# A change to a kernel

A Trainium2 kernel in raw Bass. Each change is traced through the code before it is run; then its result is given, and at the end why.

## The inputs

From the reference program:

~~~python
D_MODEL = 1024
BATCH = 1
SEQ = 256
DEPTH = 2
CHUNK = 64
Q_BLOCK = 128
MLA_HEADS = 8
MLA_NOPE = 64
MLA_ROPE = 32
MLA_V = 64
Q_LORA = 384
KV_LORA = 256
ROPE_THETA = 10000.0
SB_HEADS = 8
SB_DIM = 64
C_HEADS = 16
C_DIM = 64
LEFT_CHUNKS = 8
BAND = (LEFT_CHUNKS + 1) * CHUNK
REL_CLIP = 256
D_FF = -(-8 * D_MODEL // (3 * 256)) * 256
EVEN_IN = Q_LORA + KV_LORA + MLA_ROPE + 3 * SB_HEADS * SB_DIM
MIX_EVEN = MLA_HEADS * MLA_V + SB_HEADS * SB_DIM
MIX_ODD = C_HEADS * C_DIM
N_EVEN = (DEPTH + 1) // 2
N_ODD = DEPTH // 2
RMS_EPS = 1e-6
DEPTH_2 = 1
HEAD_DIM = 64
W_BR = D_MODEL // 2
N_BRANCH = 3
H_A = W_BR // HEAD_DIM
MOBA_BLOCK = 256
MOBA_TOPK = 3
MOBA_QCHUNK = 32
DIL_PAIRS = ((128, 1), (512, 4), (2048, 16))
N_DIL = len(DIL_PAIRS)
H_B = W_BR // HEAD_DIM
DIL_QCHUNK = 64
H_C = W_BR // HEAD_DIM
KV_C = 2
SWA_WINDOW = 128
N_BUCKETS = 32
REL_MAX_DIST = 2048
H_TOT = H_A + N_DIL * H_B + H_C
OFF_A = 0
OFF_B = H_A
OFF_C = H_A + N_DIL * H_B
EPS = 1e-6
def setup_inputs(seed=0):
    out = dict(first_inputs(seed))
    for name, value in second_inputs(seed + 1).items():
        if name != "x":
            out[name + "_2"] = value
    return out
def setup_inputs(seed=0):
    import zlib
    import numpy as np
    out = dict(_drawn_inputs(seed))
    spreads = {}
    factors = {'ev_g_cq': 8.0,
     'ev_g_ckv': 6.355,
     'od_rel_bias': 4.66,
     'ln_g_2': 8.0,
     'qk_g_2': 8.0,
     'sinks_2': 189.834,
     'rel_bias_2': 2.863}
    for name, (base, spread) in spreads.items():
        noise = np.random.default_rng([zlib.crc32(name.encode()), seed]).standard_normal(out[name].shape)
        drawn = base * np.exp(spread * noise) if base else spread * noise
        out[name] = __import__('jax').numpy.asarray(drawn.astype(out[name].dtype))
    for name, factor in factors.items():
        out[name] = (out[name] * factor).astype(out[name].dtype)
    return out
~~~

## The kernel

This version passes the check below. Parts that the changes do not touch are left out, as marked.

~~~python
import math
from contextlib import ExitStack
import numpy as np
import concourse.bass as bass
from concourse import mybir
P = 128
TB = 2
S = TB * P
D = 1024
KT = D // P
FF = 2816
FT = 256
# ... lines 13 to 15 left out
HD = 64
# ... lines 17 to 22 left out
STICK_TOP = 30.0 * HD ** 0.5
# ... lines 24 to 37 left out
        self.bank = 0
# ... lines 39 to 43 left out
def build_program(nc, x, w_in0, w_uq, w_ukv, w_out0, w_qkv, rel_band, w_out1, w_gate, w_up, w_down, g_final,
# ... lines 45 to 52 left out
    with ctx:
        def sb(name, shape, dt=f32):
            return ctx.enter_context(nc.sbuf_tensor(name, shape, dt))
        def sem(name):
            return ctx.enter_context(nc.semaphore(name))
        h = sb("h", [P, TB, D])
        uT_hi = sb("uT_hi", [P, KT, S], f32r)
        uT_lo = sb("uT_lo", [P, KT, S], f32r)
        oT_hi = sb("oT_hi", [P, KT, S], f32r)
        oT_lo = sb("oT_lo", [P, KT, S], f32r)
# ... lines 63 to 69 left out
        prT = sb("prT", [P, 2, 2, 384])
# ... lines 71 to 73 left out
        ident = sb("ident", [P, P])
# ... lines 75 to 124 left out
        acc = [ctx.enter_context(nc.psum_tensor(f"acc{i}", [P, 512], f32)) for i in range(4)]
        pair_ps = ctx.enter_context(nc.psum_tensor("pair_ps", [P, 2, 512], f32))
        turn_ps = ctx.enter_context(nc.psum_tensor("turn_ps", [P, 2, 512], f32))
        qkT_ps, out_ps = acc[2], acc[3][:, :]
        turn_banks = [turn_ps[:, 0, :], turn_ps[:, 1, :]]
        pair_banks = [pair_ps[:, 0, :], pair_ps[:, 1, :]]
        acc_banks = [acc[0][:, :], acc[1][:, :]]
        stream_banks = {norm: pair_banks + ([acc[0][:, :], acc[2][:, :]] if norm in (FFN0, FFN1) else turn_banks)
# ... lines 133 to 135 left out
        side_banks = [acc[2][:, :], acc[3][:, :]]
        mla_banks = [pair_banks[0], pair_banks[1], side_banks[0], pair_banks[0], pair_banks[1],
                     turn_banks[0], turn_banks[1], turn_banks[0]]
        mla_probs = [logit[:, t, :, :] for t in range(3)] + [keeps[0]]
        def probs_of(kind, t):
# ... lines 141 to 148 stand in the diff
        first_full = sem("first_full")
        second_full = sem("second_full")
        first_hi = sem("first_hi")
# ... lines 152 to 162 left out
        turned = sem("turned")
# ... lines 164 to 178 left out
        logit_read = sem("logit_read")
# ... lines 180 to 183 left out
        prT_act = sem("prT_act")
        prT_dve = sem("prT_dve")
        normed = sem("normed")
        out_done = sem("out_done")
        out_hi = sem("out_hi")
        out_read = sem("out_read")
# ... lines 190 to 217 left out
        def since(e, s, v):
            if isinstance(v, int) and v <= 0:
                return
            e.wait_ge(s, v)
# ... lines 222 to 227 left out
        def _(sp):
# ... lines 229 to 271 left out
            def unit_in_halves(kt0):
                v = view(4, 512)
                for k0, full in ((0, (first_full, second_full)[n.slot]), (2, raw_full[n.slot])):
                    for i in range(2):
                        sp.dma_start(v[:, k0:k0 + 2, 256 * i:256 * i + 256],
                                     rows(w_in0, kt0 + k0, 2, bass.ds(672 + 512 * i, 256))).then_inc(full, 16)
# ... lines 278 to 321 left out
        def _(pool):
# ... lines 323 to 336 left out
            pool.dma_start(class_rows[:, P - 1:S - 1], thin[16:32, :]).then_inc(rel_stored, 16)
# ... lines 338 to 352 left out
            for g in range(2, 4):
                pool.wait_ge(unit_used, FFN_UNITS[1] + 2 + 7 * g)
                pool.dma_start(bias[:, g, :, 0:P], bass.AP(class_rows.tensor, 8 * (g - 2) * (S - 1),
                                                           [[1, P], [S - 1, 8], [1, P]])).then_inc(bias_full[g], 16)
# ... lines 357 to 374 left out
        def _(pe):
# ... lines 376 to 379 left out
            mm, transpose = nc.tensor.matmul, nc.tensor.transpose
# ... lines 381 to 416 left out
            def unit_in_halves(kt0, between=None):
                count = kt0 // 4 + 1
                for k0, ready in ((0, first_lo), (2, lo_done)):
# ... lines 420 to 423 left out
                    for blk in range(TB):
                        last = kt0 + k0 == 6
# ... lines 426 to 455 left out
            def turn(tile, nkt, banks):
                for k in range(nkt):
# ... lines 458 to 460 left out
                    if k % 2 or k == nkt - 1:
                        done.then_inc(turned, 1)
                        n.bank = n.bank + 1
            def turn_part(norm, blk, part):
                for kt in range(4 * part, 4 * part + 4):
                    c0 = (kt % 2) * S + blk * P
                    done = transpose(stream_banks[norm][kt // 2][:, c0:c0 + P], h[:, blk, P * kt:P * kt + P], ident[:, :])
                    if blk == 1 and kt % 2:
                        done.then_inc(turned, 1)
# ... lines 470 to 483 left out
            def closing_unit(kt0, ahead=0, norm=None):
# ... lines 485 to 515 left out
                n.fresh = n.bank
                n.bank = n.bank + 4
                n.h = added + 4
            def turn_tokens(t, bank):
                for i in range(4):
                    src = qkv[:, i // 2, i % 2, P * (t % 4):P * (t % 4) + P]
                    done = transpose(bank[:, P * i:P * i + P], src, ident[:, :])
                done.then_inc(qkT_done, 1)
                n.turn = n.turn + 1
            def turn_heads(tile, t, bank):
                for i in range(4):
                    done = transpose(bank[0:MLA_QK, P * i:P * i + P], tile[:, i % 2, 2 * t + i // 2, :], ident[:, :])
                done.then_inc(qkT_done, 1)
# ... lines 529 to 557 stand in the diff
                    c0 = P + HD * (t % 4 // 2)
                    return window_kvs[:, blk, c0:c0 + HD]
                return qkv[:, 2, blk, c0:c0 + HD]
            def values(kind, t, pair0):
# ... lines 562 to 569 stand in the diff
                        v = v_mla[:, blk, c0:c0 + HD] if kind == "mla" else value_columns(t, blk, c0)
                        if kind == "classes":
                            done = mm(bank[HD * j:HD * j + HD, P * blk:P * blk + P], v,
                                      prT[:, t % 2, j, P * blk:P * blk + P], start=True, stop=True, skip_group_check=True)
                            continue
                        done = mm(bank[HD * j:HD * j + HD, P * blk:S], v,
                                  prT[:, t % 2, j, S * blk:S * blk + S - P * blk],
                                  start=blk == 0, stop=blk == 1, skip_group_check=True)
                done.then_inc(out_done, 1)
            def turn_outputs(t, pair0, turn0, outs):
                pe.wait_ge(out_copied, pair0 + (t + 1) - 16)
                pe.wait_ge(out_read, pair0 + t)
# ... lines 582 to 599 left out
            def project_and_attend(widths, kind, qk, copied, outs=head_outs, closing=None, classes=False):
# ... lines 601 to 603 left out
                for width in widths:
                    for k0 in (0, 4):
                        def between(blk, s=s):
                            if s == 0 and blk == 1:
                                group_ready(qk, copied)
                                pe.wait_ge(out_read, pair0)
# ... lines 610 to 634 left out
            def halves(x_hi, x_lo, kts, width, first, last, between):
                def run(blk):
                    for step in between[blk]:
                        step()
                chunk_unit(x_hi, x_lo, kts, width, first, last, run)
            def chunk_of(width, *between):
                for i, k0 in enumerate((0, 4)):
                    halves(uT_hi, uT_lo, range(k0, k0 + 4), width, k0 == 0, k0 == 4, between[2 * i:2 * i + 2])
# ... lines 643 to 654 left out
            def band_mixer():
                pair0, turn0, copied = n.pair, n.turn, 2 * n.chunk
                def turned(t, after):
                    def run():
                        pe.wait_ge(acc_read, copied + after)
                        since(pe, qkT_read, turn0 + t)
                        turn_tokens(t, qkT_ps[:, :])
                    return run
                def logs(t):
                    return lambda: logits("band", t, pair0, turn0)
                def probs(t):
                    return lambda: turn_probs("band", t, pair0)
                def vals(t):
                    def run():
                        pe.wait_ge(acc_read, copied + (6 if t < 4 else 12))
                        values("band", t, pair0)
# ... lines 671 to 697 stand in the diff
                n.pair = pair0 + 8
                pe.wait_ge(out_read, n.pair)
                closing_unit(6, 3, FFN1)
            def first_mixer():
                def distances():
                    pe.wait_ge(tables, 32)
                    pe.wait_ge(gains_full, 32)
                    mm(acc[2][0:40, 0:REL], tabT[:, :], onehot[:, :], start=True, stop=True).then_inc(tab_done, 1)
                def stick_turns(t0, copied):
                    def run():
                        pe.wait_ge(acc_read, copied)
                        if t0 == 0:
                            pe.wait_ge(rel_ready, 1)
                        else:
                            pe.wait_ge(turned_lo, n.bank)
                        for j in range(2):
                            turn_tokens(t0 + j, side_banks[j])
                    return run
                def sb_logits(t):
                    return lambda: logits("sb", t, 0, 0)
                def sb_probs(t):
                    return lambda: turn_probs("sb", t, 0)
                def sb_values(t):
                    def run():
                        pe.wait_ge(acc_read, 10)
                        values("sb", t, 0)
                    return run
                def turn_cq():
# ... lines 726 to 728 left out
                def turn_ckv():
# ... lines 730 to 732 left out
                def turn_queries(t):
                    def run():
                        if t < 2:
                            pe.wait_ge(qk_ready, 1)
                            pe.wait_ge(logit_read, 4)
                        turn_mla(q_mla, t, t)
                    return run
# ... lines 740 to 748 left out
                def out_piece(i, blk, halves=(0, 1), first=False, last=False):
                    return output_piece(order[i], i, blk, halves, first, last)
                none = ()
# ... lines 752 to 768 stand in the diff
                pe.wait_ge(lo_done, n.unit + 1)
                pe.wait_ge(out_read, 4)
# ... lines 771 to 773 left out
                logits("mla", 0, 4, 8)
# ... lines 775 to 777 left out
                logits("mla", 1, 4, 8)
                out_piece(1, 0, (0,))
                turn_keys(3)
                logits("mla", 2, 4, 8)
# ... lines 782 to 788 left out
                pe.wait_ge(logit_read, 8)
# ... lines 790 to 792 left out
                pe.wait_ge(out_read, 6)
# ... lines 794 to 800 left out
                pe.wait_ge(out_read, 8)
# ... lines 802 to 862 left out
            for g in range(3):
                project_and_attend((512, 512, 512), ("last", "last", "classes")[g], g * 2 + 3, g * 6 + 36,
                                   classes=g > 0)
# ... lines 866 to 871 left out
            def turn_full():
                pe.wait_ge(logit_read, n.pair + 4)
# ... lines 874 to 878 left out
            for i in range(3):
                if i:
                    turn_branch(i, turn_banks)
                for half in range(2):
# ... lines 883 to 885 left out
                    if step == 1:
                        pe.wait_ge(out_read, n.pair)
                    pe.wait_ge(turned_lo, n.bank)
# ... lines 889 to 894 left out
            pe.wait_ge(turned_lo, n.bank)
# ... lines 896 to 901 left out
            pe.wait_ge(turned_lo, n.bank)
# ... lines 903 to 905 left out
        def _(act):
# ... lines 907 to 910 left out
            act.dma_start(ident[:, :], identity).then_inc(ident_full, 16)
# ... lines 912 to 920 left out
            def round_unit(ahead=2, width=UNIT):
# ... lines 922 to 924 left out
                activation(w_hi[:, slot, 0:width], w_raw[:, slot, 0:width], ACT.Copy).then_inc(hi_done, 1)
            def raw_target(n, ahead):
                return n.raw_base + ((n.raw_local + ahead) // RING + 1) * 32
            def slot_step(width=UNIT, ahead_exists=True):
                if ahead_exists:
                    round_unit(2, width)
                n.next_unit()
                n.raw_local += 1
# ... lines 933 to 936 left out
            def split_banks(dst, kt0, nkt, banks, norm=None):
                for k0 in range(0, nkt, 2):
                    m = min(2, nkt - k0)
                    act.wait_ge(turned, n.bank + 1)
# ... lines 941 to 950 left out
            def root_of(sums, ln, y, count):
                link(activation(ln, sums, ACT.Ln, bias=eps[:, 0:1], scale=1.0 / count))
                activation(y, ln, ACT.Exp, scale=-0.5).then_inc(root, 1)
# ... lines 954 to 994 left out
            def copy_pair(t):
                bank = qk_banks[t]
                act.wait_ge(qkT_done, n.turn + 1)
                activation(qkT[:, t, 0:S], bank[:, 0:S], ACT.Copy, scale=g_now[:, 0:1])
                activation(qkT[:, t, S:2 * S], bank[:, S:2 * S], ACT.Copy,
                           scale=g_now[:, 1:2]).then_inc(qkT_read, 1)
                n.turn = n.turn + 1
            def keep_odds(t):
                odds, keep = logit[:, t % 3, :, :], keeps[t % 2]
                act.wait_ge(logit_read, t + 1)
                link(activation(odds, odds, ACT.Exp, scale=HD ** -0.5))
                since(act, prob_done, t - 1)
                link(activation(keep, odds, ACT.Ln, bias=1.0))
                activation(keep, keep, ACT.Exp, scale=-1.0).then_inc(keep_done, 1)
            def exponentiate(kind, t, pair0, head0):
                act.wait_ge(max_done, pair0 + (t + 1) - 4)
                pr = probs_of(kind, t)
                for blk in range(TB):
                    cols = block_cols(kind, blk)
                    for j in range(2):
                        head = slice(2 * (t % 4) + j, 2 * (t % 4) + j + 1)
# ... lines 1016 to 1028 stand in the diff
                if 2 <= s:
                    copy_probs(s - 2, pair0, kind)
            def project(chunks, early=0):
# ... lines 1032 to 1042 left out
            def project_and_attend(chunks, kind, head0=0, gains=None, prefetch=(UNIT,) * 6, after={}, outs=head_outs, late=(),
                                   classes=False):
                pair0 = n.pair
                n.classes = classes
                def copy_outputs(t):
                    act.wait_ge(out_done, pair0 + (t + 1))
# ... lines 1049 to 1051 left out
                    activation(dst, src, ACT.Copy).then_inc(out_copied, 1)
# ... lines 1053 to 1083 left out
            def heads_copy(half):
                def run(blk):
                    dst = qkv[:, 0:2, blk, 256 * half:256 * half + 256]
                    copy_part(blk, [(dst, acc[blk][:, :].rearrange("p (i c) -> p i c", i=2), ACT.Copy,
                                     scale_of(blk))])
                return run
            def v_copy(blk):
                copy_part(blk, [(qkv[:, 2, blk, :], acc[blk][:, :], ACT.Copy, scale_of(blk))])
            def turned_copy(dst, bank):
                act.wait_ge(qkT_done, n.turn + 1)
                activation(dst, bank[0:dst.shape[0], :], ACT.Copy).then_inc(qkT_read, 1)
                n.turn = n.turn + 1
            def band_mixer():
                pair0 = n.pair
                def turned(t):
                    turned_copy(qkT[:, t % 4, :], qkT_ps[:, :])
# ... lines 1100 to 1108 stand in the diff
                copy(0)
                copy(1)
                slot_step()
                turned(0)
                slot_step()
# ... lines 1114 to 1124 stand in the diff
                v_copy(0)
# ... lines 1126 to 1154 stand in the diff
                v_copy(0)
# ... lines 1156 to 1171 stand in the diff
                def cq_copy(blk):
                    copy_part(blk, [(cq[:, blk, :], acc[blk][:, 0:384], ACT.Copy, scale_of(blk))])
                def ckv_copy(blk):
                    copy_part(blk, [(ckv[:, blk, :], acc[blk][:, 0:256], ACT.Copy, scale_of(blk)),
                                    (k_rot[:, blk, :], acc[blk][:, 256:288], ACT.Copy, scale_of(blk))])
                def uq_copy(i):
                    def run(blk):
                        copy_part(blk, [(q_mla[:, blk, 4 * i:4 * i + 4, :].rearrange("p n c -> p (n c)"),
                                         acc[blk][:, 0:384], ACT.Copy, scale_of(blk))])
                    return run
                def ukv_copy(i):
                    def run(blk):
                        src = acc[blk][:, :].rearrange("p (n c) -> p n c", c=128)
# ... lines 1185 to 1199 left out
                copy = heads_copy(0)
                copy(0)
                copy(1)
# ... lines 1203 to 1211 left out
                keep_odds(1)
                slot_step(1152)
# ... lines 1214 to 1223 stand in the diff
                ckv_copy(0)
                keep_odds(2)
# ... lines 1226 to 1231 left out
                split_banks(uT_hi, 0, 2, side_banks, CKV)
                v_copy(0)
                v_copy(1)
                act.wait_ge(rel_stored, 16 * 3)
                scaled_by(CQ)
# ... lines 1237 to 1263 stand in the diff
                mla_copy(4)
                slot_step()
                mla_copy(5)
                exponentiate("mla", 0, 4, 0)
# ... lines 1268 to 1284 stand in the diff
            def copy_qkv(i, banks=acc[0:2]):
                def done():
                    if i < 2:
                        since(act, qkT_done, n.turn)
                    else:
                        since(act, out_done, n.used)
                    copy_chunk(plain(lambda blk: qkv[:, i, blk, :], banks=banks))
                return done
            def head_norm(i):
                since(act, summed, n.sums)
# ... lines 1295 to 1321 left out
            def swiglu():
                n0, b0 = n.written, n.bank
                def gate(c):
# ... lines 1325 to 1330 left out
                    activation(hid_e, hid_e, ACT.Exp, scale=-1.0).then_inc(gate_exp, 1)
                def split_hidden(c, kt=0):
                    act.wait_ge(turned, b0 + c + 1)
# ... lines 1334 to 1358 left out
            def half_of(unit, half):
# ... lines 1360 to 1362 left out
                activation(w_hi[:, unit, c], w_raw[:, unit, c], ACT.Copy).then_inc(hi_done if half else first_hi, 1)
# ... lines 1364 to 1417 left out
            def sigmoid():
                act.wait_ge(acc_read, n.chunk * 2)
                link(activation(square[:, :, :], square[:, :, :], ACT.Ln, bias=1.0))
                activation(square[:, :, :], square[:, :, :], ACT.Exp, scale=-1.0).then_inc(gate_exp, 1)
# ... lines 1422 to 1431 left out
            def factors(i, lo, hi):
                def run():
                    act.wait_ge(comb_d, i + 1)
                    activation(comb[:, lo:hi, :, :], comb[:, lo:hi, :, :], ACT.Exp).then_inc(comb_a, 1)
                return run
            def gate_exponentials(step):
                since(act, swish_done, 3) if step == 0 else act.wait_ge(gated, step)
# ... lines 1439 to 1465 left out
        def _(dve):
# ... lines 1467 to 1474 left out
            def split_unit(ahead=2, width=UNIT):
                slot = (n.slot + ahead) % RING
                dve.wait_ge(hi_done, n.unit + (ahead + 1))
                v.tensor_tensor(w_lo[:, slot, 0:width], w_raw[:, slot, 0:width],
                                w_hi[:, slot, 0:width].bitcast(f32), ALU.subtract).then_inc(lo_done, 1)
            def slot_step(width=UNIT, ahead_exists=True):
                if ahead_exists:
                    split_unit(2, width)
                n.next_unit()
            def split_banks(hi, lo, kt0, nkt, banks, norm=None):
                for k0 in range(0, nkt, 2):
                    m = min(2, nkt - k0)
                    dve.wait_ge(turned_hi, n.bank + 1)
# ... lines 1488 to 1522 left out
            def add_quarter(i, unit=0):
# ... lines 1524 to 1530 left out
                v.tensor_tensor(h[:, blk, c], acc[2 * blk + half][:, :], h[:, blk, c], ALU.add).then_inc(h_ready, 1)
            def change_stream(norm):
# ... lines 1533 to 1539 left out
                split_banks(uT_hi, uT_lo, 4, 4, banks[2:], norm)
# ... lines 1541 to 1543 left out
            def maxima(kind, t, pair0, head0, bias_of):
                pr = probs_of(kind, t)
                dve.wait_ge(logit_done, pair0 + (t + 1))
                since(dve, prT_done, pair0 + max(t - 2, 0) if kind != "mla" else pair0)
                if kind == "classes":
                    class_maxima(t, pr[:, :, 0:S].rearrange("p j (b c) -> p j b c", b=TB), pair0, bias_of)
                    return
# ... lines 1551 to 1557 stand in the diff
                for blk in range(TB):
                    done = v.tensor_reduce(negmax8[:, blk, 2 * (t % 4):2 * (t % 4) + 2], pr[:, :, key_cols(blk)[0]],
                                           op=ALU.max, axis=AX.X, negate=True)
                done.then_inc(max_done, 1)
# ... lines 1562 to 1568 stand in the diff
                v.tensor_reduce(negmax8[:, :, 2 * t:2 * t + 2].rearrange("p b j -> p j b"), pr, op=ALU.max, axis=AX.X,
                                negate=True).then_inc(max_done, 1)
            def stick_odds(t):
                pr = logit[:, t % 3, :, :]
                dve.wait_ge(logit_done, t + 1)
# ... lines 1574 to 1580 stand in the diff
            def stick_left(t):
                dve.wait_ge(keep_done, t + 1)
                for blk in range(TB):
                    cols = key_cols(blk)[0]
                    width = cols.stop - cols.start
                    for j in range(2):
                        done = v.tensor_tensor_scan(sticks[t % 2][:, j, cols][:, ::-1], keeps[t % 2][:, j, cols][:, ::-1],
                                                    ones[:, 0:width], 1.0, ALU.mult, ALU.mult)
                link(done)
# ... lines 1590 to 1599 stand in the diff
                for blk in range(TB):
                    for j in range(2):
                        pr = probs_of(kind, t)[:, j, key_cols(blk)[0]]
                        done = v.tensor_scalar_mul(pr, pr, rtotal[:, t % 2, blk, j:j + 1])
                done.then_inc(normed, 1)
            def outputs(kind, t, pair0, kt0):
# ... lines 1606 to 1611 stand in the diff
                v.tensor_scalar_mul(heads[:, :, bass.ds(head0 + 2 * t, 2), :], o, 1.0).then_inc(out_read, 1)
                if t == 3:
# ... lines 1614 to 1622 left out
            def attention_step(kind, s, pair0, head0, bias_of):
                if s < 4:
                    maxima(kind, s, pair0, head0, bias_of)
                if 1 <= s < 5:
                    copy_probs(s - 1, pair0, kind)
            def band_mixer():
                pair0 = n.pair
                def table(t, cols):
                    return bias[:, 2 + t // 4, 2 * (t % 4):2 * (t % 4) + 2, back(cols)]
                def tops(t):
                    maxima("band", t, pair0, None, table)
# ... lines 1634 to 1642 stand in the diff
                tops(0)
                tops(1)
# ... lines 1645 to 1673 stand in the diff
                norm(6)
                slot_step()
                norm(7)
# ... lines 1677 to 1688 stand in the diff
                    if s >= early:
                        slot_step()
# ... lines 1691 to 1694 left out
            def project_and_attend(units, kind, head0=0, bias_of=None, done={}, prefetch=(UNIT,) * 6, after_unit={}, late=(), closing={}, last=True):
# ... lines 1696 to 1735 left out
            def first_mixer():
# ... lines 1737 to 1744 left out
                def query_turns():
                    dve.wait_ge(acc_read, 14)
                    x = q_mla[:, :, :, HD:MLA_QK]
# ... lines 1748 to 1752 left out
                v.tensor_tensor(rel_f, acc[2][0:40, 0:REL], dist_m, ALU.add).then_inc(rel_ready, 1)
                dve.wait_ge(rel_ready, 1)
                v.tensor_copy(thin, rel_f[:, P - 1:REL:2]).then_inc(thinned, 1)
                dve.wait_ge(consts, CONSTS)
# ... lines 1757 to 1778 stand in the diff
                stick_weights(3)
                split_banks(uT_hi, uT_lo, 0, 2, side_banks, CKV)
                slot_step(1152)
                latent_scales()
# ... lines 1783 to 1798 stand in the diff
                maxima("mla", 0, 4, 0, mask)
                maxima("mla", 1, 4, 0, mask)
# ... lines 1801 to 1816 stand in the diff
                n.pair = 8
                n.qk = 1
            def swiglu(norm):
                n0, b0, e0 = n.handed, n.bank, n.exps
                def gate(c):
                    dve.wait_ge(gate_exp, e0 + c + 1)
                    step_ps = turn_ps if isinstance(c, int) and c == 0 else pair_ps
# ... lines 1824 to 1831 left out
                def split_hidden(c, kt=0):
                    dve.wait_ge(turned_hi, b0 + c + 1)
                    lo, hi = [t[:, kt:kt + 2, :].rearrange("p k t -> p (k t)") for t in (oT_lo, oT_hi)]
                    v.tensor_tensor(lo, turn_ps[:, 0, :], hi.bitcast(f32), ALU.subtract).then_inc(turned_lo, 1)
# ... lines 1836 to 1905 left out
            def swish_gate(i):
                n.exps += 1
                dve.wait_ge(gate_exp, n.exps)
                v.tensor_tensor(swish[:, i, :, :], swish[:, i, :, :], square[:, :, :], ALU.mult)\
                    .then_inc(swish_done, 1)
            def window_keys():
# ... lines 1912 to 1920 left out
                scale = stat[:, 2, 0:4].rearrange("p (b n) -> p b n", b=TB)
# ... lines 1922 to 1996 left out
            for i in range(3):
                if i:
                    split_banks(oT_hi, oT_lo, 4 * (i % 2), 4, turn_banks)
                for half in range(2):
# ... lines 2001 to 2012 left out
                    dve.wait_ge(gate_exp, n.exps)
# ... lines 2014 to 2075 left out
~~~

## The check

Each version is built for the chip and then run in the instruction-level simulator with its race detector on. The run must end, and the outputs must be finite and agree with the reference within bounds. A version can fail by a data race, a semaphore race, a deadlock, NaN or inf, wrong values, a read of memory that it has not written, or a refusal by the build. The simulator fills memory that was never written with NaN and refuses most reads of bytes that still belong to an earlier tile.

## Change 1, to the kernel above

~~~diff
--- before.py
+++ after.py
@@ -141,8 +141,18 @@
             return mla_probs[t] if kind == "mla" else logit[:, t % 3, :, :]
         def branch_banks(i, half):
             return acc[2:4] if (i, half) != (0, 0) else acc[0:2]
+        def logit_tile(kind, t):
+            return turn_ps if kind in ("sb", "band") and t % 2 else pair_ps
+        def prob_tile(kind, t):
+            return pair_ps if (kind, t) == ("band", 5) else turn_ps
         def out_bank(kind, t):
-            return pair_banks[t % 2] if kind == "mla" or (kind == "band" and t > 3) else out_ps
+            if kind in ("sb", "band"):
+                return two_outs(t - t % 2)[:, S * (t % 2):S * (t % 2) + S]
+            return pair_banks[t % 2] if kind == "mla" else out_ps
+        def two_outs(t):
+            return acc[3][:, :] if t < 4 else pair_banks[t // 2 - 2]
+        copied_ahead = {"band": {3: 1, 5: 4, 7: 5}, "sb": {3: 2}}
+        read_ahead = {"band": {0: 2, 1: 4, 4: 6, 5: 7, 6: 8}, "sb": {0: 2, 2: 4}}
         x_loaded = [sem(f"x_loaded{i}") for i in range(TB)]
         ident_full = sem("ident_full")
         gains_full = sem("gains_full")
@@ -529,29 +539,39 @@
                 n.turn = n.turn + 1
             def logits(kind, t, pair0, turn0):
                 pe.wait_ge(qkT_read, turn0 + (t + 1))
-                since(pe, logit_read, pair0 + t)
+                if kind in copied_ahead:
+                    if t % 2 == 0:
+                        since(pe, logit_read, pair0 + t - 1)
+                    if t in copied_ahead[kind]:
+                        pe.wait_ge(prT_act, pair0 + copied_ahead[kind][t])
+                        pe.wait_ge(prT_dve, pair0 + copied_ahead[kind][t])
+                else:
+                    since(pe, logit_read, pair0 + t)
                 for j in range(2):
                     if kind == "mla":
                         q, k = [tile[0:MLA_QK, t, S * j:S * j + S] for tile in (qkT, kT_mla)]
                     else:
                         q, k = [qkT[HD * j:HD * j + HD, t % 4, S * i:S * i + S] for i in range(2)]
-                    mm(pair_ps[:, j, 0:128], q[:, 0:128], k[:, 0:128], start=True, stop=True)
+                    mm(logit_tile(kind, t)[:, j, 0:128], q[:, 0:128], k[:, 0:128], start=True, stop=True)
                     if kind == "classes":
-                        done = mm(pair_ps[:, j, 128:256], q[:, 128:256], k[:, 128:256], start=True, stop=True)
+                        done = mm(logit_tile(kind, t)[:, j, 128:256], q[:, 128:256], k[:, 128:256], start=True, stop=True)
                     else:
-                        done = mm(pair_ps[:, j, 128:384], q[:, 128:256], k, start=True, stop=True)
+                        done = mm(logit_tile(kind, t)[:, j, 128:384], q[:, 128:256], k, start=True, stop=True)
                 done.then_inc(logit_done, 1)
             def turn_probs(kind, t, pair0):
                 if kind == "mla" or kind == "band":
                     pe.wait_ge(normed, pair0 + (t + 1) - 4)
                 else:
                     pe.wait_ge(prob_done, pair0 + (t + 1))
-                since(pe, prT_act, pair0 + t)
-                since(pe, prT_dve, pair0 + t)
+                if kind in read_ahead and t in read_ahead[kind]:
+                    pe.wait_ge(logit_read, pair0 + read_ahead[kind][t])
+                else:
+                    since(pe, prT_act, pair0 + t)
+                    since(pe, prT_dve, pair0 + t)
                 for j in range(2):
                     for i in range(prob_width(kind) // P):
-                        done = transpose(turn_ps[:, j, P * i:P * i + P], probs_of(kind, t)[:, j, P * i:P * i + P],
-                                         ident[:, :])
+                        done = transpose(prob_tile(kind, t)[:, j, P * i:P * i + P],
+                                         probs_of(kind, t)[:, j, P * i:P * i + P], ident[:, :])
                 done.then_inc(prT_done, 1)
             def value_columns(t, blk, c0):
                 if n.window:
@@ -562,8 +582,10 @@
                 pe.wait_ge(prT_act, pair0 + (t + 1))
                 pe.wait_ge(prT_dve, pair0 + (t + 1))
                 bank = out_bank(kind, t)
-                if kind != "last" and kind != "classes":
-                    since(pe, out_read, pair0 + t if bank is out_ps else pair0 + t - 1)
+                if kind == "mla":
+                    since(pe, out_read, pair0 + t - 1)
+                elif kind in read_ahead and t < 4:
+                    since(pe, out_read, pair0 + t - t % 2)
                 for blk in range(TB):
                     for j in range(2):
                         c0 = P * (t % 4) + HD * j
@@ -671,27 +693,27 @@
                     return run
                 none = ()
                 chunk_of(512, none, none, none, none)
-                chunk_of(512, none, (turned(0, 2),), (turned(1, 2),), (logs(0),))
-                chunk_of(512, (logs(1),), (turned(2, 4),), (turned(3, 4), probs(0)), (logs(2),))
-                chunk_of(512, (logs(3), probs(1)), (vals(0),), (probs(2), vals(1)), (probs(3), vals(2)))
-                chunk_of(512, none, (turned(4, 8), vals(3)), (turned(5, 8),), (logs(4),))
-                chunk_of(512, (logs(5),), (turned(6, 10),), (turned(7, 10), probs(4)), (logs(6),))
-                logs(7)()
+                chunk_of(512, none, (turned(0, 2),), (turned(1, 2),), (logs(0), logs(1)))
+                chunk_of(512, none, (turned(2, 4),), (turned(3, 4), probs(0)), (logs(2), logs(3)))
+                chunk_of(512, none, (probs(1),), (vals(0), vals(1)), (probs(2),))
+                chunk_of(512, (probs(3),), (turned(4, 8),), (turned(5, 8),), (logs(4), logs(5), vals(2), vals(3)))
+                chunk_of(512, none, (turned(6, 10),), (turned(7, 10), probs(4)), (logs(6), logs(7)))
                 probs(5)()
                 pe.wait_ge(out_read, pair0 + 4)
                 pe.wait_ge(qkT_read, turn0 + 8)
                 pe.wait_ge(lo_done, n.unit + 1)
                 output_piece(0, 0, 1, first=True)
-                pe.wait_ge(logit_read, pair0 + 8)
+                pe.wait_ge(prT_act, pair0 + 6)
+                pe.wait_ge(prT_dve, pair0 + 6)
                 vals(4)()
+                vals(5)()
                 probs(6)()
                 output_piece(0, 0, 0, first=True).then_inc(unit_used, 1)
-                vals(5)()
                 probs(7)()
                 output_piece(2, 1, 0)
                 vals(6)()
+                vals(7)()
                 output_piece(2, 1, 1).then_inc(unit_used, 1)
-                vals(7)()
                 pe.wait_ge(out_read, pair0 + 6)
                 output_piece(4, 2, 0)
                 output_piece(4, 2, 1).then_inc(unit_used, 1)
@@ -752,17 +774,17 @@
                 unit_in_halves(0)
                 unit_in_halves(4, distances)
                 n.chunk = n.chunk + 1
-                chunk_of(384, none, (stick_turns(0, 2),), (sb_logits(0),), none)
-                chunk_of(512, (sb_logits(1),), none, (turn_cq,), (sb_probs(0),))
-                chunk_of(288, (sb_probs(1),), (stick_turns(2, 6),), none, (sb_logits(2),))
-                chunk_of(512, none, (sb_logits(3),), (turn_ckv,), none)
+                chunk_of(384, none, (stick_turns(0, 2),), (sb_logits(0), sb_logits(1)), none)
+                chunk_of(512, none, none, (turn_cq,), (sb_probs(0),))
+                chunk_of(288, (sb_probs(1),), (stick_turns(2, 6),), none, (sb_logits(2), sb_logits(3)))
+                chunk_of(512, none, none, (turn_ckv,), none)
                 pe.wait_ge(turned_lo, n.bank - 1)
-                halves(oT_hi, oT_lo, range(3), 384, True, True, (none, (sb_values(0),)))
-                halves(oT_hi, oT_lo, range(3), 384, True, True, ((sb_probs(2),), (sb_values(1),)))
+                halves(oT_hi, oT_lo, range(3), 384, True, True, (none, (sb_values(0), sb_values(1))))
+                halves(oT_hi, oT_lo, range(3), 384, True, True, ((sb_probs(2),), none))
                 pe.wait_ge(turned_lo, n.bank)
-                halves(uT_hi, uT_lo, range(2), 512, True, True, (none, (sb_probs(3), sb_values(2))))
+                halves(uT_hi, uT_lo, range(2), 512, True, True, ((sb_probs(3),), none))
                 halves(uT_hi, uT_lo, range(2), 512, True, True,
-                       (none, (turn_queries(0), turn_queries(1), sb_values(3))))
+                       ((sb_values(2), sb_values(3)), (turn_queries(0), turn_queries(1))))
                 turn_queries(2)()
                 turn_queries(3)()
                 turn_keys(0)
@@ -1016,13 +1038,17 @@
                         done = activation(pr[:, j, cols], pr[:, j, cols], ACT.Exp,
                                           bias=negmax8[:, blk, head], accum_out=total8[:, blk, head])
                 done.then_inc(prob_done, 1)
-            def copy_probs(t, pair0, kind=None):
+            def copy_probs(t, pair0, kind):
                 act.wait_ge(prT_done, pair0 + (t + 1))
                 width = prob_width(kind)
-                activation(prT[:, t % 2, 0, 0:width], turn_ps[:, 0, 0:width], ACT.Copy).then_inc(prT_act, 1)
+                activation(prT[:, t % 2, 0, 0:width], prob_tile(kind, t)[:, 0, 0:width], ACT.Copy).then_inc(prT_act, 1)
             def round_outputs(kind, t, pair0, kt0):
                 act.wait_ge(out_done, pair0 + (t + 1))
                 activation(oT_hi[:, kt0 + t, :], out_bank(kind, t)[:, 0:S], ACT.Copy).then_inc(out_hi, 1)
+            def round_two(kind, t, pair0, kt0):
+                act.wait_ge(out_done, pair0 + (t + 2))
+                activation(oT_hi[:, kt0 + t:kt0 + t + 2, :].rearrange("p k t -> p (k t)"), two_outs(t), ACT.Copy)\
+                    .then_inc(out_hi, 2)
             def attention_step(kind, s, pair0, head0):
                 if 1 <= s < 5:
                     exponentiate(kind, s - 1, pair0, head0)
@@ -1100,9 +1126,9 @@
                 def exps(t):
                     exponentiate("band", t, pair0, 0)
                 def probs(t):
-                    copy_probs(t, pair0)
+                    copy_probs(t, pair0, "band")
                 def outs(t):
-                    round_outputs("band", t, pair0, 0)
+                    round_two("band", t, pair0, 0)
                 slot_step()
                 slot_step()
                 copy = heads_copy(0)
@@ -1114,11 +1140,11 @@
                 turned(1)
                 copy = heads_copy(1)
                 copy(0)
+                exps(0)
                 copy(1)
-                exps(0)
-                slot_step()
+                slot_step()
+                exps(1)
                 turned(2)
-                exps(1)
                 slot_step()
                 turned(3)
                 probs(0)
@@ -1126,29 +1152,27 @@
                 exps(2)
                 v_copy(1)
                 slot_step()
+                exps(3)
                 probs(1)
+                slot_step()
+                copy = heads_copy(0)
                 outs(0)
-                exps(3)
-                slot_step()
+                copy(0)
                 probs(2)
-                outs(1)
-                copy = heads_copy(0)
-                copy(0)
+                copy(1)
                 probs(3)
-                outs(2)
-                copy(1)
                 slot_step()
                 turned(4)
-                outs(3)
                 slot_step()
                 turned(5)
                 copy = heads_copy(1)
                 copy(0)
+                exps(4)
+                outs(2)
                 copy(1)
-                exps(4)
-                slot_step()
+                slot_step()
+                exps(5)
                 turned(6)
-                exps(5)
                 slot_step()
                 turned(7)
                 probs(4)
@@ -1156,16 +1180,14 @@
                 exps(6)
                 v_copy(1)
                 probs(5)
-                slot_step()
                 exps(7)
+                slot_step()
                 outs(4)
                 probs(6)
                 slot_step()
-                outs(5)
                 probs(7)
+                slot_step()
                 outs(6)
-                slot_step()
-                outs(7)
                 n.pair = pair0 + 8
                 slot_step()
             def first_mixer():
@@ -1214,10 +1236,10 @@
                 split_banks(oT_hi, 0, 3, side_banks, CQ)
                 copy = heads_copy(1)
                 copy(0)
-                copy_probs(0, 0)
+                copy_probs(0, 0, "sb")
                 copy(1)
                 slot_step()
-                copy_probs(1, 0)
+                copy_probs(1, 0, "sb")
                 for t in range(2, 4):
                     turned_copy(qkT[:, t, :], side_banks[t - 2])
                 slot_step()
@@ -1237,27 +1259,25 @@
                 slot_step(1024)
                 copy = uq_copy(0)
                 copy(0)
-                round_outputs("sb", 0, 0, 4)
                 copy(1)
                 slot_step(1024)
-                copy_probs(2, 0)
+                round_two("sb", 0, 0, 4)
+                copy_probs(2, 0, "sb")
                 copy = uq_copy(1)
                 copy(0)
-                round_outputs("sb", 1, 0, 4)
                 copy(1)
                 n.norm = CKV
                 slot_step()
+                copy_probs(3, 0, "sb")
                 copy = ukv_copy(0)
                 copy(0)
-                copy_probs(3, 0)
-                round_outputs("sb", 2, 0, 4)
                 copy(1)
                 slot_step()
+                round_two("sb", 2, 0, 4)
                 copy = ukv_copy(1)
                 copy(0)
                 mla_copy(0)
                 mla_copy(1)
-                round_outputs("sb", 3, 0, 4)
                 mla_copy(2)
                 copy(1)
                 mla_copy(3)
@@ -1268,17 +1288,17 @@
                 mla_copy(6)
                 mla_copy(7)
                 exponentiate("mla", 1, 4, 0)
-                copy_probs(0, 4)
+                copy_probs(0, 4, "mla")
                 exponentiate("mla", 2, 4, 0)
-                copy_probs(1, 4)
+                copy_probs(1, 4, "mla")
                 exponentiate("mla", 3, 4, 0)
                 round_outputs("mla", 0, 4, 0)
                 round_outputs("mla", 1, 4, 0)
-                copy_probs(2, 4)
+                copy_probs(2, 4, "mla")
                 slot_step()
                 slot_step()
                 round_outputs("mla", 2, 4, 0)
-                copy_probs(3, 4)
+                copy_probs(3, 4, "mla")
                 round_outputs("mla", 3, 4, 0)
                 n.pair = 8
                 slot_step()
@@ -1551,7 +1571,8 @@
                 scale = (MLA_QK if kind == "mla" else HD) ** -0.5
                 for blk in range(TB):
                     cols, mask_cols = key_cols(blk)
-                    done = v.scalar_tensor_tensor(pr[:, :, cols][:, :, ::-1], pair_ps[:, :, cols][:, :, ::-1], scale,
+                    done = v.scalar_tensor_tensor(pr[:, :, cols][:, :, ::-1],
+                                                  logit_tile(kind, t)[:, :, cols][:, :, ::-1], scale,
                                                   bias_of(t, mask_cols), ALU.mult, ALU.add)
                 done.then_inc(logit_read, 1)
                 dve.wait_ge(logit_read, pair0 + (t + 1))
@@ -1562,7 +1583,8 @@
             def class_maxima(t, pr, pair0, bias_of):
                 for blk in range(TB):
                     cols = block_cols("classes", blk)
-                    done = v.scalar_tensor_tensor(pr[:, :, blk, ::-1], pair_ps[:, :, cols][:, :, ::-1], HD ** -0.5,
+                    done = v.scalar_tensor_tensor(pr[:, :, blk, ::-1],
+                                                  logit_tile("classes", t)[:, :, cols][:, :, ::-1], HD ** -0.5,
                                                   bias_of(t), ALU.mult, ALU.add)
                 done.then_inc(logit_read, 1)
                 dve.wait_ge(logit_read, pair0 + (t + 1))
@@ -1574,7 +1596,7 @@
                 since(dve, prT_done, t - 2)
                 for blk in range(TB):
                     cols, mask_cols = key_cols(blk)
-                    done = v.scalar_tensor_tensor(pr[:, :, cols], pair_ps[:, :, cols], STICK_TOP,
+                    done = v.scalar_tensor_tensor(pr[:, :, cols], logit_tile("sb", t)[:, :, cols], STICK_TOP,
                                                   m_strict[:, mask_cols].unsqueeze(1).broadcast_to(
                                                       [P, 2, mask_cols.stop - mask_cols.start]), ALU.min, ALU.add)
                 done.then_inc(logit_read, 1)
@@ -1590,10 +1612,10 @@
             def stick_weights(t):
                 pr = logit[:, t % 3, :, :]
                 v.tensor_tensor(pr, pr, sticks[t % 2], ALU.mult).then_inc(prob_done, 1)
-            def copy_probs(t, pair0, kind=None):
+            def copy_probs(t, pair0, kind):
                 dve.wait_ge(prT_done, pair0 + (t + 1))
                 width = prob_width(kind)
-                v.tensor_copy(prT[:, t % 2, 1, 0:width], turn_ps[:, 1, 0:width]).then_inc(prT_dve, 1)
+                v.tensor_copy(prT[:, t % 2, 1, 0:width], prob_tile(kind, t)[:, 1, 0:width]).then_inc(prT_dve, 1)
             def normalise(kind, t, pair0):
                 dve.wait_ge(prob_done, pair0 + (t + 1))
                 link(v.reciprocal(rtotal[:, t % 2, :, :], total8[:, :, 2 * (t % 4):2 * (t % 4) + 2]))
@@ -1606,6 +1628,10 @@
                 dve.wait_ge(out_hi, pair0 + (t + 1))
                 v.tensor_tensor(oT_lo[:, kt0 + t, :], out_bank(kind, t)[:, 0:S],
                                 oT_hi[:, kt0 + t, :].bitcast(f32), ALU.subtract).then_inc(out_read, 1)
+            def two_outputs(kind, t, pair0, kt0):
+                dve.wait_ge(out_hi, pair0 + (t + 2))
+                lo, hi = [x[:, kt0 + t:kt0 + t + 2, :].rearrange("p k t -> p (k t)") for x in (oT_lo, oT_hi)]
+                v.tensor_tensor(lo, two_outs(t), hi.bitcast(f32), ALU.subtract).then_inc(out_read, 2)
             def token_outputs(t, pair0, head0):
                 dve.wait_ge(out_turned, pair0 + (t + 1) - 16)
                 o = qkT_ps[:, 0:S].rearrange("p (b n d) -> p b n d", b=TB, n=2)
@@ -1634,9 +1660,9 @@
                 def norm(t):
                     normalise("band", t, pair0)
                 def probs(t):
-                    copy_probs(t, pair0)
+                    copy_probs(t, pair0, "band")
                 def outs(t):
-                    outputs("band", t, pair0, 0)
+                    two_outputs("band", t, pair0, 0)
                 for _ in range(4):
                     slot_step()
                 dve.wait_ge(band_ready, 1)
@@ -1645,29 +1671,28 @@
                 norm(0)
                 slot_step()
                 norm(1)
+                slot_step()
                 probs(0)
-                slot_step()
                 tops(2)
                 tops(3)
+                norm(2)
+                slot_step()
                 probs(1)
-                norm(2)
+                norm(3)
                 slot_step()
                 outs(0)
-                norm(3)
                 probs(2)
                 slot_step()
-                outs(1)
                 probs(3)
+                slot_step()
+                tops(4)
+                tops(5)
+                norm(4)
                 outs(2)
                 slot_step()
-                outs(3)
-                slot_step()
-                tops(4)
-                norm(4)
-                slot_step()
-                tops(5)
                 norm(5)
                 probs(4)
+                slot_step()
                 tops(6)
                 tops(7)
                 probs(5)
@@ -1677,12 +1702,9 @@
                 outs(4)
                 probs(6)
                 slot_step()
-                outs(5)
                 probs(7)
+                slot_step()
                 outs(6)
-                slot_step()
-                outs(7)
-                slot_step()
                 n.pair = pair0 + 8
             def project(done, after_unit={}, early=0):
                 for s in range(6):
@@ -1757,22 +1779,22 @@
                 dve.wait_ge(eps_set, 2)
                 slot_step()
                 stick_odds(0)
+                stick_odds(1)
                 slot_step()
                 stick_left(0)
                 stick_weights(0)
-                stick_odds(1)
                 slot_step(1152)
                 stick_left(1)
                 stick_weights(1)
                 slot_step(1152)
                 split_banks(oT_hi, oT_lo, 0, 3, side_banks, CQ)
-                copy_probs(0, 0)
-                copy_probs(1, 0)
+                copy_probs(0, 0, "sb")
+                copy_probs(1, 0, "sb")
                 slot_step()
                 stick_odds(2)
+                stick_odds(3)
                 slot_step()
                 stick_left(2)
-                stick_odds(3)
                 stick_weights(2)
                 slot_step(1152)
                 stick_left(3)
@@ -1783,16 +1805,14 @@
                 dve.wait_ge(rel_stored, 16 * 3)
                 key_turns()
                 slot_step(1024)
-                outputs("sb", 0, 0, 4)
-                copy_probs(2, 0)
+                two_outputs("sb", 0, 0, 4)
+                copy_probs(2, 0, "sb")
                 slot_step(1024)
-                outputs("sb", 1, 0, 4)
                 query_turns()
-                slot_step()
-                copy_probs(3, 0)
-                outputs("sb", 2, 0, 4)
-                slot_step()
-                outputs("sb", 3, 0, 4)
+                copy_probs(3, 0, "sb")
+                slot_step()
+                two_outputs("sb", 2, 0, 4)
+                slot_step()
                 slot_step()
                 mask = lambda t, cols: m_chunk[:, back(cols)].unsqueeze(1).broadcast_to(
                     [P, 2, cols.stop - cols.start])
@@ -1801,16 +1821,16 @@
                 normalise("mla", 0, 4)
                 maxima("mla", 2, 4, 0, mask)
                 normalise("mla", 1, 4)
-                copy_probs(0, 4)
+                copy_probs(0, 4, "mla")
                 maxima("mla", 3, 4, 0, mask)
-                copy_probs(1, 4)
+                copy_probs(1, 4, "mla")
                 normalise("mla", 2, 4)
                 outputs("mla", 0, 4, 0)
                 outputs("mla", 1, 4, 0)
-                copy_probs(2, 4)
+                copy_probs(2, 4, "mla")
                 normalise("mla", 3, 4)
                 slot_step()
-                copy_probs(3, 4)
+                copy_probs(3, 4, "mla")
                 outputs("mla", 2, 4, 0)
                 outputs("mla", 3, 4, 0)
                 slot_step()
~~~

### Trace

1. Hunks in order.
- Helpers: `logit_tile` (odd sb/band pairs go to `turn_ps`, else `pair_ps`), `prob_tile` (band 5 goes to `pair_ps`), `out_bank`/`two_outs` (two pairs share one bank), and the tables `copied_ahead` and `read_ahead`.
- PE `logits`, `turn_probs`, `values`: banks and waits on `logit_read`, `prT_act`, `prT_dve`, `out_read`.
- PE band schedule, then PE sb schedule.
- ACT `copy_probs`, new `round_two` (`out_hi` += 2), ACT band and first-mixer order, explicit kinds.
- DVE `maxima`, `class_maxima`, `stick_odds`, `copy_probs`: tile choice only. New `two_outputs` (`out_read` += 2), DVE band and first-mixer order.

2. Band use of `turn_ps`, in PE order. Does each write follow the last read?
- logits 1: the earlier user is the norm's stream banks, split into `uT_lo`, which chunk 0 already consumed.
- probs 0 waits `logit_read` pair0+2, the read of logits 1.
- logits 3 waits `prT_act` and `prT_dve` +1. probs 1 waits `logit_read` +4.
- probs 2 and 3 wait prT +2 and +3. logits 5 waits prT +4.
- probs 4 waits `logit_read` +6. logits 7 waits prT +5. probs 6 waits `logit_read` +8. probs 7 waits prT +7.
Every change of tenant has its wait.

3. Band use of `pair_ps`. logits 2, 4, 6 wait `logit_read` +1, +3, +5, the counts reached by reads 0, 2, 4. probs 5 goes to `pair_ps` after `logit_read` +7, the read of logits 6. vals 4 writes `pair_banks[0]` after `pe.wait_ge(prT_act, pair0 + 6)` and the same on `prT_dve`; vals 6 writes `pair_banks[1]` under the same waits. Both readers name `prob_tile(kind, t)`, so ACT reads bank 0 and DVE bank 1 of the right tile. No bank overlap.

4. Output banks. vals 0 and 1 fill columns 0:256 and 256:512 of `acc[3]`; could the second `start` lose the first result? The Trainium skill's PSUM page says `first_mm` clears bits, not data, over bank and quadrants. Pair 0 is finished (`stop=blk == 1`) before pair 1 starts, and matmuls run in order, so only bits of finished sums are cleared. Within a pair, j=0 and j=1 lie in different quadrants. `round_two` waits `out_done` +2, so no engine reads the bank while pair 1 is written. vals 2 and 3 wait `out_read` +2. Pairs 4/5 and 6/7 have a `pair_ps` bank each.

5. Is `prT[:, t % 2]` reused too early? copy t follows `prT_done` t+1. On PE, probs 2 follows vals 0 and 1, probs 3 follows vals 1, probs 4 and 5 follow vals 2 and 3, probs 6 and 7 follow vals 4 and 5. The SBUF tile `logit[:, t % 3]` keeps its wait: maxima 3 needs `prT_done` +1, maxima 7 needs +5. `negmax8` columns for t=4 are rewritten after norm 0..3, each of which waited `prob_done`. `qkT[:, t % 4]`: turned 4 follows logits 3 on PE. `qkv[:, 2]` is rewritten in chunk 5, after vals 3 in chunk 4.

6. Deadlock, band, first half.
- Chunk 1: logits 0 and 1 need `qkT_read` 2; ACT does turned 0 and 1 before `copy(0)`, `exps(0)`. DVE has done four slots, then tops 0 and 1, so exps 0 proceeds.
- Chunk 2: probs 0 needs norm 0 (from exps 0). logits 3 needs both copies of probs 0; DVE has it after slot 5, which waits only for ACT's slot after `turned(2)`; ACT has `probs(0)` before `v_copy(0)`.
- exps 2 needs tops 2, which follows DVE probs 0. No cycle.
- Chunk 3: probs 1 needs norm 1 and tops 3. vals 0 and 1 need prT +2; on ACT exps 3 precedes probs 1, and tops 3 precedes DVE probs 1. probs 2 needs norm 2, already issued.

7. Deadlock, second half.
- Chunk 4: probs 3 needs norm 3 and DVE probs 2, before DVE's next slot. logits 5 needs copy 3 on both engines, ahead of ACT turned 4 and DVE tops 4. vals 2 needs `out_read` +2 from DVE outs 0. ACT `exps(4)` needs tops 4; ACT `outs(2)` needs vals 3; neither waits on the later `copy(1)`.
- Chunk 5: probs 4 needs norm 5's predecessor norm 4 and tops 5. logits 7 needs DVE probs 4, which stands before tops 6. ACT exps 6 needs tops 6, behind DVE's slot that pairs with ACT's slot before `turned(7)`.
- Tail: probs 5 needs norm 5 and tops 6. `output_piece(0, 0, 1)` needs `out_read` +4 from outs 2. probs 6 needs norm 6 and tops 7; norm 7 needs exps 7, after ACT probs 5. DVE's slot between norm 6 and norm 7 needs ACT's slot, now just after `exps(7)`, which waits only `max_done` 8, already raised by tops 7.
- ACT's slot after probs 6 needs the first closing unit used, which PE marks after probs 6. The next needs the second unit, marked after vals 7; both engines copy probs 7 before that slot.

8. Slot counts. DVE hunk one goes from seven slots to eight, hunk two from three to two: 15 with the four leading and one unprinted-in-diff `slot_step()` between norm 6 and 7, as before. On ACT, moved slots balance likewise (16). Closes.

9. sb schedule. logits 1 in `turn_ps` follows both input units, which needed `uT_lo` for kt 4..7. probs 0 waits `logit_read` 2; logits 2 waits 1; logits 3 waits prT 2; probs 2 waits `logit_read` 4; probs 3 waits prT 3. vals 0 and 1 precede probs 2. vals 3 waits prT 4, so later `turn_banks` use by `turn_keys` follows the last read; `turn_queries` for t<2 waits `logit_read` 4.
DVE `stick_odds(3)` waits `prT_done` 1 and logits 3, whose copies DVE has issued earlier. `stick_odds(1)` now precedes a DVE slot and needs ACT's copies of pairs 0 and 1; those ACT lines are left out, but both transposes still come from one `stick_turns` call.

10. sb outputs use `acc[3]`, also `side_banks[1]`. The cq tenant is released by `turned_lo` n.bank-1, and pairs 2/3 turned there by `qkT_read` 4 in logits 3. ACT `round_two("sb", 0, …)` stands after its slot; DVE `two_outputs` waits `out_hi` 2. vals 2 needs `out_read` 2. DVE query_turns waits `acc_read` 14, met by `uq_copy(1)`, before copy 3; PE probs 3 needs only prT 3. No cycle.

11. Operands. `two_outs` is [P, 512], one bank; `oT_hi[:, kt:kt+2, :]` is contiguous and flattens to 512. `two_outputs` has one PSUM input and one SBUF input, within the VectorE rule. The same rearranged operands stand in `split_hidden`. `then_inc(out_hi, 2)` is a compute increment above one. The Trainium skill's overview lists compute increments of 1; whether 2 is refused is not shown. The count itself is consistent: waiters ask for even values after each pair. `prob_width("band")` was already asked for by `turn_probs`, so the width matches.

12. Other kinds. mla keeps `since(pe, out_read, pair0 + t - 1)`; last and classes keep no output wait and their `logit_read` and prT waits; counters still advance by four or eight per phase. After the band, PE waits `out_read` n.pair before the pair banks are turned over to FFN1.

13. No fault was found. The riskiest new access is probs 5 in `pair_ps` followed by vals 4 in the same bank; `pe.wait_ge(prT_act, pair0 + 6)` with its `prT_dve` twin closes it. What remains is the increment of 2 and the unprinted ACT order in the first mixer. The forecast is a pass.

Verdict before the run: it passes the check (chance of passing: 83 in 100).

### Result

The version passed the check. It also gave the right result on a Trainium2 chip.

## Why change 1 passed

A near version failed with a data race:

~~~text
PsumBankConflict: PSUM bank conflict (core 0): DVE READ(acc3) and the earlier Activation READ(acc3) both use PSUM bank 3, partitions 0-31, and nothing orders them: the earlier instruction is Activation instruction #81 and engine DVE is only synchronized with Activation instructions through #80.
Prior Instruction I-4921 : ACT Activation wait:S[out_done]>=2 out=[dt.float32r@oT_hi_set+1280:[[2048, 128], [1, 256]]] in=[dt.float32@acc3_set+256:[[512, 128], [1, 256]], 0, 1, 0] func=ActivationFunctionType.Copy  update:S[out_hi]++1
[cut]
~~~

From that version to this one (the hunks that bear on the fault; 12 others are left out):

~~~diff
--- before.py
+++ after.py
@@ -148,7 +148,8 @@
         def out_bank(kind, t):
             if kind in ("sb", "band"):
-                bank = acc[3][:, :] if t < 4 else pair_banks[t // 2 - 2]
-                return bank[:, S * (t % 2):S * (t % 2) + S]
+                return two_outs(t - t % 2)[:, S * (t % 2):S * (t % 2) + S]
             return pair_banks[t % 2] if kind == "mla" else out_ps
+        def two_outs(t):
+            return acc[3][:, :] if t < 4 else pair_banks[t // 2 - 2]
         copied_ahead = {"band": {3: 1, 5: 4, 7: 5}, "sb": {3: 2}}
         read_ahead = {"band": {0: 2, 1: 4, 4: 6, 5: 7, 6: 8}, "sb": {0: 2, 2: 4}}
@@ -1045,4 +1046,8 @@
                 act.wait_ge(out_done, pair0 + (t + 1))
                 activation(oT_hi[:, kt0 + t, :], out_bank(kind, t)[:, 0:S], ACT.Copy).then_inc(out_hi, 1)
+            def round_two(kind, t, pair0, kt0):
+                act.wait_ge(out_done, pair0 + (t + 2))
+                activation(oT_hi[:, kt0 + t:kt0 + t + 2, :].rearrange("p k t -> p (k t)"), two_outs(t), ACT.Copy)\
+                    .then_inc(out_hi, 2)
             def attention_step(kind, s, pair0, head0):
                 if 1 <= s < 5:
@@ -1261,6 +1262,5 @@
                 copy(1)
                 slot_step(1024)
-                round_outputs("sb", 0, 0, 4)
-                round_outputs("sb", 1, 0, 4)
+                round_two("sb", 0, 0, 4)
                 copy_probs(2, 0, "sb")
                 copy = uq_copy(1)
@@ -1630,4 +1629,8 @@
                 v.tensor_tensor(oT_lo[:, kt0 + t, :], out_bank(kind, t)[:, 0:S],
                                 oT_hi[:, kt0 + t, :].bitcast(f32), ALU.subtract).then_inc(out_read, 1)
+            def two_outputs(kind, t, pair0, kt0):
+                dve.wait_ge(out_hi, pair0 + (t + 2))
+                lo, hi = [x[:, kt0 + t:kt0 + t + 2, :].rearrange("p k t -> p (k t)") for x in (oT_lo, oT_hi)]
+                v.tensor_tensor(lo, two_outs(t), hi.bitcast(f32), ALU.subtract).then_inc(out_read, 2)
             def token_outputs(t, pair0, head0):
                 dve.wait_ge(out_turned, pair0 + (t + 1) - 16)
@@ -1808,6 +1806,5 @@
                 key_turns()
                 slot_step(1024)
-                outputs("sb", 0, 0, 4)
-                outputs("sb", 1, 0, 4)
+                two_outputs("sb", 0, 0, 4)
                 copy_probs(2, 0, "sb")
                 slot_step(1024)
~~~

The easiest place to break is `acc[3]`, where `two_outs` puts two pairs side by side. ACT and DVE both read that bank. The PSUM skill page says two engines on one bank and quadrant collide even when both read, at disjoint columns too.

The near version shows it. Its ACT instruction waits `out_done` >= 2, reads `acc3` +256 and writes `oT_hi` +1280 (5 × 256), so it is `round_outputs("sb", 1, 0, 4)`. The DVE reader was synchronized only through ACT #80; it is likely `outputs("sb", 0, 0, 4)`, which waits for one `out_hi`. The message does not print the DVE instruction.

Here `round_two` reads both halves in one ACT instruction after `out_done` reaches pair0 + t + 2. `two_outputs` starts with `dve.wait_ge(out_hi, pair0 + (t + 2))`, so no ACT read of the bank is left to overlap. vals 2 then waits `out_read` 2, which closes the other side.

The starting kernel kept single reads of `out_ps` safe another way: `values` of pair t waited `out_read` pair0 + t, so ACT's read of pair 1 could not begin before DVE had finished pair 0. The near version on a chip: not run.

The trace in hindsight. The forecast was right. Steps 4 and 10 quote the deciding waits, but only against PE writes; the ACT-against-DVE read conflict is never raised, and step 13 ranks `pair_ps` as riskiest.

False words:
- Step 6, "DVE has it after slot 5": four leading slots plus two precede `probs(0)`, so six.
- Step 7, "waits only `max_done` 8": the formula gives pair0 + 4, which is 12 after `n.pair = 8`.
- Step 10, "pairs 2/3 turned there": pair 2 goes to `side_banks[0]`; only pair 3 of these uses `acc[3]`.
- Step 10, "needs only prT 3": `prob_done` 4 is also awaited.

Step 9 rested partly on left-out ACT lines. The run settles the increment of 2 and the slot order: no refusal, no deadlock.

To carry over. When two results are packed into one PSUM bank and quadrant, check readers against readers as well: each engine's read must be ordered against the other engine's reads of that bank and quadrant, not just of its own columns.
